# Forward pass of a multi-block attention network, 256 tokens of width 2048

A Trainium2 kernel in raw Bass, and a series of changes to it. Each change is traced through the code, then its result is given.

Python code fills one instruction queue per engine. `Eng.do` attaches an increment of that engine's semaphore and returns a (semaphore, count) token, and later instructions wait on such tokens. Weight units are loaded into eight raw slots, split by ScalarE and VectorE into a high and a low float32r part in four slots, and consumed by TensorE as three matmuls per product. Projections are generators that take PSUM banks from `bank()`, yield between units and hand their banks to an evacuation callback, so that adaLN sums, sine tables and attention heads can be emitted in between. One SBUF arena is reused under many names (`XN`, `SGM`, `QK`, `GBA`, `GBB`), and the tokens, together with each engine's in-order queue, order one use after another.

## The inputs

The reference program's inputs, by name, type and shape:

~~~text
x: float32 [1, 256, 2048]
c: float32 [1, 2048]
positions: int32 [1, 256]
ada_w: float32 [2, 2048, 6144]
ada_b: float32 [2, 6144]
norm_g: float32 [2, 2048]
ret_w_in: float32 [1, 2048, 12288]
ret_gn_g: float32 [1, 4096]
ret_w_out: float32 [1, 4096, 2048]
mla_w_in: float32 [1, 2048, 3136]
mla_q_norm_g: float32 [1, 512]
mla_w_uq: float32 [1, 512, 3072]
mla_kv_norm_g: float32 [1, 512]
mla_w_ukv: float32 [1, 512, 4096]
mla_w_out: float32 [1, 2048, 2048]
final_norm_g: float32 [2048]
attn_norm_gain_2: float32 [1, 2048]
w_in_2: float32 [1, 2048, 6160]
forget_bias_2: float32 [1, 16]
fox_out_gain_2: float32 [1, 1024]
dil_out_gain_2: float32 [1, 1024]
w_out_2: float32 [1, 2048, 2048]
ffn_norm_gain_2: float32 [1, 2048]
peer_query_2: float32 [1, 2048, 2048]
peer_sub_keys_2: float32 [1, 8, 2, 128, 128]
peer_down_2: float32 [1, 16384, 2048]
peer_up_2: float32 [1, 16384, 2048]
final_norm_gain_2: float32 [2048]
~~~

## The kernel

This version passes the check below. Parts that the changes do not touch are left out, as marked.

~~~python
from contextlib import ExitStack
import numpy as np
import concourse.bass as bass
from concourse import mybir
from concourse.alu_op_type import AluOpType as ALU
F = mybir.dt.float32
FR = mybir.dt.float32r
I32 = mybir.dt.int32
U32 = mybir.dt.uint32
ACT = mybir.ActivationFunctionType
AX = mybir.AxisListType
D = 2048
R = 4
NB = 8
NG = 8
EPS = 1e-6
TWO_PI_INV = 0.15915494309189535
C1 = 6.28125
C2 = 0.0019350051879882812
C3 = 3.0199157663e-07
MAGIC = 12582912.0
PI_IN = 3.1415925
K_ID, K_ONE, K_PM, K_PD, K_TRI = 0, 128, 256, 384, 512
K_CM, K_INV, K_IOTA = 640, 1024, 1026
K_DM, K_DC, K_DS = 1042, 1426, 1682
K_END = 1938
# ... lines 27 to 43 left out
    def both(mask, add):
        full = np.where(mask, add, np.float32(-1e30)).astype(np.float32)
        return np.concatenate([full[0:128, 0:128], full[128:256, :]], axis=1)
# ... lines 47 to 66 left out
    def __init__(self, ap):
        self.ap = ap
        self.free = []
def build(nc, A, out):
    ctx = ExitStack()
    with ctx:
        def sem(name):
            return ctx.enter_context(nc.semaphore(name))
        class Eng:
            def __init__(self, name):
                self.name, self.q, self.n, self.seen = name, [], 0, {}
                self.sem = sem("s_" + name)
            def wait(self, *toks):
                for t in toks:
                    if t is None:
                        continue
                    if isinstance(t, list):
                        self.wait(*t)
                        continue
                    s, v = t
                    if self.seen.get(id(s), 0) < v:
                        self.seen[id(s)] = v
                        self.q.append(lambda e, s=s, v=v: e.wait_ge(s, v))
            def do(self, fn, *toks):
                self.wait(*toks)
                self.n += 1
                self.q.append(lambda e: fn(e).then_inc(self.sem, 1))
                return (self.sem, self.n)
            def mute(self, fn, *toks):
                self.wait(*toks)
                self.q.append(fn)
            def dma(self, dst, src, s, *toks, **kw):
                self.wait(*toks)
                self.q.append(lambda e: e.dma_start(dst, src, **kw).then_inc(s.sem, 16))
                s.n += 16
                return (s.sem, s.n)
            def run(self, e):
                for fn in self.q:
                    fn(e)
        class DSem:
            def __init__(self, name):
                self.sem, self.n = sem(name), 0
        PE, V, S, G, SP = (Eng(n) for n in ("pe", "dve", "act", "pool", "sp"))
# ... lines 110 to 117 left out
        ps = ctx.enter_context(nc.psum_tensor("ps", [128, NB, 512], F))
        def at(off, *shape, of=arena):
            n = int(np.prod(shape))
            (lo, _), seg = next((k, v) for k, v in of.items() if k[0] <= off and off + n <= k[1])
            a = seg[:, off - lo:off - lo + n]
            if len(shape) == 2:
                a = a.rearrange("p (a b) -> p a b", a=shape[0])
            if len(shape) == 3:
                a = a.rearrange("p (a b c) -> p a b c", a=shape[0], b=shape[1])
            return a
        KB = 256
        X = at(0, 2, D)
        HT = (at(16 * KB, 16, 256, of=arena_r), at(32 * KB, 16, 256, of=arena_r))
        RAWS = 48 * KB
        HLS = 80 * KB
        YG = 112 * KB
        GBA = at(144 * KB, D)
        GBB = at(152 * KB, D)
        W = 160 * KB
        small = [192 * KB]
        def sm(*shape):
            off = small[0]
            small[0] += int(np.prod(shape))
            return at(off, *shape)
        cst = sm(K_DM)
        IDN = cst[:, K_ID:K_ID + 128]
        ONES = cst[:, K_ONE:K_ONE + 128]
        TRI = cst[:, K_TRI:K_TRI + 128]
        cosM, sinM = sm(256), sm(256)
        KR = sm(256)
        LBO = small[0]
        LB = [sm(384) for _ in range(2)]
        PTB = [sm(384) for _ in range(2)]
# ... lines 151 to 158 left out
        SQ = sm(2, 4)
# ... lines 160 to 162 left out
        def bank():
            n = 0
            while banks[turn[0] % NB].free is None:
                turn[0] += 1
                n += 1
                assert n < NB
            b = banks[turn[0] % NB]
            turn[0] += 1
            f, b.free = b.free, None
            return b, f
# ... lines 173 to 177 left out
        def send():
            while sent[0] < len(plan) and (sent[0] < 8 or sent[0] - 8 in raw_free):
# ... lines 180 to 184 left out
                sent[0] += 1
        def free_raw(i, *toks):
            raw_free[i] = list(toks)
            send()
        def split_next():
            while conv[0] < limit[0] and plan[conv[0]][0] != "w" and conv[0] in landed:
                if plan[conv[0]][0] == "ada":
                    ada_unit(conv[0], *plan[conv[0]][3])
                conv[0] += 1
            i = conv[0]
            j = hl_turn[0] % 4
            if i >= limit[0] or i not in landed or hl_free[j] is None:
                return False
            n = plan[i][1]
            raw = raws[i % 8][0][:, 0:n]
            hi, lo = parts[j][0][:, 0:n], parts[j][1][:, 0:n]
            r = S.do(lambda e: e.copy(hi, raw), landed[i], *hl_free[j])
            q = V.do(lambda e: e.tensor_tensor(lo, raw, hi.bitcast(F), ALU.subtract), r)
            hl_free[j] = None
            hl_turn[0] += 1
            split_of[i] = (hi, lo, [r, q], j)
            conv[0] += 1
            free_raw(i, q)
            return True
        def take_w():
            while plan[pos[0]][0] == "ada":
                pos[0] += 1
            i = pos[0]
            assert plan[i][0] == "w"
            while i not in split_of:
                assert split_next()
            hi, lo, toks, j = split_of[i]
            pos[0] += 1
            PE.wait(*toks)
            return hi, lo, j
        def give_w(j, tok):
            hl_free[j] = [tok]
            while split_next():
                pass
            given[0] += 1
            ada_sum(False)
        def rows(src, k0, nk, c, n):
            return src[k0:k0 + nk * 128, c:c + n].rearrange("(k p) n -> p k n", p=128)
        def unit(src, k0, c, n=512, nk=2):
            return lambda ap: [(ap[:, 0:nk * n].rearrange("p (k n) -> p k n", k=nk), rows(src, k0, nk, c, n))]
        ticks = []
        def addw(fns, n=1024):
            for fn in fns:
                plan.append(("w", n, fn, None))
                if ticks and sum(p[0] == "w" for p in plan) % 9 in (1, 3, 5, 7, 8):
                    plan.append(ticks.pop(0))
        def ada_entry(layer, g, u):
            return ("ada", 1024, unit(A["ada_w"][layer], u * 256, g * 512), (layer, g, u))
        def cols512(src, c, nu=8):
            for u in range(nu):
                addw([unit(src, u * 256, c)])
# ... lines 241 to 244 left out
        def qk_unit(h, u):
            def f(ap):
                v = ap.rearrange("p (k n) -> p k n", k=2)
                return [(v[:, :, 0:256], rows(ret_in, u * 256, 2, h * 256, 256)),
                        (v[:, :, 256:512], rows(ret_in, u * 256, 2, 2048 + h * 256, 256))]
            return f
        def head_units(src, c, hw, o, n):
            def part(a):
                def f(ap):
                    v = ap[:, 0:8 * n].rearrange("p (k h n) -> p k h n", k=2, h=4)
                    return [(v[:, k], src[(2 * a + k) * 128:(2 * a + k + 1) * 128, c:c + 4 * hw].rearrange(
                        "p (h n) -> p h n", h=4)[:, :, o:o + n]) for k in range(2)]
                return f
            return [part(0), part(1)]
        def kr_unit(a):
            def f(ap):
                v = ap.rearrange("p (k n) -> p k n", k=8)
                return [(v[:, :, j * 64:(j + 1) * 64], rows(mla_in, a * 1024, 8, 1024, 64)) for j in range(2)]
            return f
# ... lines 264 to 316 left out
        ROWA, ROWB = at(YG, 128), at(YG + 128, 128)
        PI, PF = at(W + 2560, 256), at(W + 2816, 256)
# ... lines 319 to 329 left out
        DTAB = at(W, 8, 256)
# ... lines 331 to 333 left out
        t_eps = V.do(lambda e: e.memset(epsc, EPS))
        def mm(o, l, r, start, stop):
            return lambda e: e.matmul(o, l, r, start=start, stop=stop)
        b, f = bank()
        PE.wait(t_c, t_r)
        PE.do(lambda e, b=b: e.transpose(b.ap[:, 0:104], ROWA[0:104, :], IDN[0:104, 0:104]), *f)
        t = PE.do(lambda e, b=b: e.transpose(b.ap[:, 128:256], ROWB, IDN))
        t_ca = V.do(lambda e, b=b: e.tensor_copy(colA, b.ap[:, 0:104]), t)
        t_cb = V.do(lambda e, b=b: e.tensor_copy(colB, b.ap[:, 128:256]), t)
        b.free = [t_cb]
        t_cact = S.do(lambda e: e.activation(cact, colA[:, 0:16], ACT.Silu), t_ca)
        t_trig = []
        def trig():
            t = V.do(lambda e: e.tensor_copy(PF, PI.bitcast(I32)), t_p)
            AN, KK, RR = (at(W + 3072 + 256 * i, 256) for i in range(3))
            RQ = [at(W + 3840 + 256 * i, 256) for i in range(4)]
            k = 0
            for j, (co, si) in enumerate(((cosR, sinR), (cosM, sinM))):
                t = V.do(lambda e, j=j: e.tensor_scalar(AN, PF, cst[:, K_INV + j:K_INV + j + 1], None, ALU.mult), t, t_c)
                yield
                for dst, sh in ((co, 0.25), (si, 0.0)):
                    q = RQ[k]
                    k += 1
                    t = V.do(lambda e, sh=sh: e.tensor_scalar(KK, AN, TWO_PI_INV, sh, ALU.mult, ALU.add), t)
                    yield
                    t = V.do(lambda e: e.tensor_scalar(KK, KK, MAGIC, None, ALU.add), t)
                    yield
                    t = V.do(lambda e: e.tensor_scalar(KK, KK, MAGIC, None, ALU.subtract), t)
                    yield
                    t = V.do(lambda e: e.scalar_tensor_tensor(out=RR, in0=KK, scalar=-C1, in1=AN, op0=ALU.mult, op1=ALU.add), t)
                    yield
                    t = V.do(lambda e: e.scalar_tensor_tensor(out=RR, in0=KK, scalar=-C2, in1=RR, op0=ALU.mult, op1=ALU.add), t)
                    yield
                    t = V.do(lambda e: e.scalar_tensor_tensor(out=RR, in0=KK, scalar=-C3, in1=RR, op0=ALU.mult, op1=ALU.add), t)
                    yield
                    if sh:
                        t = V.do(lambda e: e.tensor_scalar(RR, RR, 1.5707963267948966, None, ALU.add), t)
                        yield
                    t = V.do(lambda e, q=q: e.tensor_scalar(q, RR, PI_IN, -PI_IN, ALU.min, ALU.max), t)
                    yield
                    t_trig.append(S.do(lambda e, q=q, dst=dst: e.activation(dst, q, ACT.Sin), t))
                    yield
        acc_free, fin = [None, None], []
        t_mods = {}
        def turn_of(layer, g):
            return g // 4 if layer == 0 and g < 8 else g % 2
        def ada_unit(i, layer, g, u):
            j = turn_of(layer, g)
            first = layer == 0 and g < 8
            acc = [GBB[:, j * 512 + h * 1024:(j + 1) * 512 + h * 1024] for h in range(2)] + [GBA[:, j * 512:(j + 1) * 512]]
            ada_finish()
            if u == 0:
                if len(whole) > 1:
                    ada_sum(True)
                fin_prev[j] = [acc_free[j]] * 3
                used[j] = set()
            rs = fin_prev[j]
            for kc in range(2):
                k = u * 2 + kc
                w = raws[i % 8][0][:, kc * 512:(kc + 1) * 512]
                if first and k % 4 == 3:
                    o = acc[2] if k == 3 else GBA[:, 1024:1536]
                    r = G.do(lambda e, w=w, k=k, o=o: e.tensor_scalar(o, w, cact[:, k:k + 1], None, ALU.mult),
                             rs[2], landed[i], t_cact)
                    if k > 3:
                        r = G.do(lambda e, o=o: e.tensor_tensor(acc[2], acc[2], o, ALU.add), r)
                    rs[2] = r
                    continue
                h = k % 2
                if h not in used[j]:
                    used[j].add(h)
                    rs[h] = V.do(lambda e, w=w, k=k, h=h: e.tensor_scalar(acc[h], w, cact[:, k:k + 1], None, ALU.mult),
                                 rs[h], landed[i], t_cact)
                else:
                    rs[h] = V.do(lambda e, w=w, k=k, h=h: e.scalar_tensor_tensor(
                        out=acc[h], in0=w, scalar=cact[:, k:k + 1], in1=acc[h], op0=ALU.mult, op1=ALU.add), rs[h], landed[i])
            free_raw(i, *rs)
            if u == 7:
                whole.append((given[0], layer, g, acc, rs))
        def ada_sum(now):
            if whole and (now or given[0] >= whole[0][0] + 3):
                _, layer, g, acc, rs = whole.pop(0)
                j = turn_of(layer, g)
                b, f = bank()
                PE.wait(*f)
                PE.wait(*rs)
                for m in range(4):
                    ms_ = slice(m * 128, (m + 1) * 128)
                    PE.mute(mm(b.ap[:, m:m + 1], acc[0][:, ms_], ONES[:, 0:1], True, False))
                    if layer == 0 and g < 8:
                        PE.mute(mm(b.ap[:, m:m + 1], acc[2][:, ms_], ONES[:, 0:1], False, False))
                    t = PE.do(mm(b.ap[:, m:m + 1], acc[1][:, ms_], ONES[:, 0:1], False, True))
                acc_free[j] = t
                fin.append((layer, g, b, t))
        used, whole, given = {}, [], [0]
        fin_prev = [None, None]
        def ada_finish():
            while fin:
                layer, g, b, t = fin.pop(0)
                c = layer * 48 + g * 4
                r = V.do(lambda e, b=b, c=c: e.tensor_tensor(mod[:, c:c + 4], b.ap[:, 0:4], colB[:, c:c + 4], ALU.add), t, t_cb)
                b.free = [r]
                t_mods[(layer, g)] = r
        def gate_rows(layer, dst, DG, toks, *after):
            t = None
            for g in range(4):
                ts = []
                for j in range(4):
                    c = layer * 48 + 32 + 4 * g + j
                    ts.append(V.do(lambda e, j=j, c=c: e.tensor_scalar(DG[:, j, :], IDN, mod[:, c:c + 1], None, ALU.mult),
                                   t_mods[(layer, 8 + g)], t, *after))
                yield
                b, f = bank()
                PE.wait(*f)
                t = PE.do(mm(b.ap, ONES, DG.rearrange("p a b -> p (a b)"), True, True), *ts)
                r = S.do(lambda e, b=b, g=g: e.copy(dst[:, g * 512:(g + 1) * 512], b.ap), t, *after)
                b.free = [r]
            toks.append(r)
        def stat_of(src, n, col, junk, *after):
            t = S.do(lambda e: e.activation(junk, src, ACT.Square, scale=float(n) ** -0.5, accum_out=st[:, col:col + 1]), *after)
            t = S.do(lambda e: e.activation(st[:, col:col + 1], st[:, col:col + 1], ACT.Sqrt, bias=epsc), t, t_eps)
            return V.do(lambda e: e.reciprocal(st[:, col:col + 1], st[:, col:col + 1]), t)
        def turn_over(src, ks, dst, scale, bias, waits, after, tmp):
            res = {}
            used = [list(after), list(after)]
            for p in range(ks[0] // 2, ks[1] // 2):
                b, f = bank()
                PE.wait(*f)
                for t in range(2):
                    for j in range(2):
                        k = 2 * p + j
                        tt = PE.do(lambda e, b=b, j=j, t=t, k=k: e.transpose(
                            b.ap[:, j * 256 + t * 128:j * 256 + t * 128 + 128],
                            src[:, t, k * 128:(k + 1) * 128], IDN), waits(t, k))
                rs = []
                T = at(tmp + 512 * (p % 2), 512)
                for j in range(2):
                    k = 2 * p + j
                    o, i_ = T[:, j * 256:(j + 1) * 256], b.ap[:, j * 256:j * 256 + 256]
                    sc = scale[:, k:k + 1]
                    if p % 2 == 0:
                        if bias is None:
                            fn = lambda e, o=o, i_=i_, sc=sc: e.tensor_scalar(o, i_, sc, None, ALU.mult)
                        else:
                            fn = lambda e, o=o, i_=i_, sc=sc, bi=bias[:, k:k + 1]: e.tensor_scalar(
                                o, i_, sc, bi, ALU.mult, ALU.add)
                        rs.append(V.do(fn, tt, *used[0]))
                    else:
                        if bias is None:
                            fn = lambda e, o=o, i_=i_, sc=sc: e.activation(o, i_, ACT.Copy, scale=sc)
                        else:
                            fn = lambda e, o=o, i_=i_, sc=sc, bi=bias[:, k:k + 1]: e.activation(
                                o, i_, ACT.Identity, scale=sc, bias=bi)
                        rs.append(S.do(fn, tt, *used[1]))
                b.free = rs
                h, lo = (x[:, 2 * p:2 * p + 2, :].rearrange("p a b -> p (a b)") for x in dst)
                r = S.do(lambda e, h=h, T=T: e.copy(h, T), *rs, *after)
                q = V.do(lambda e, h=h, lo=lo, T=T: e.tensor_tensor(lo, T, h.bitcast(F), ALU.subtract), r, *rs)
                used[p % 2] = [q]
                res[2 * p] = res[2 * p + 1] = [r, q]
            return res
        def split(src, hi, lo, n, after):
            res = {}
            for i in range(0, n, 1024):
# ... lines 498 to 503 left out
        def norm(t_X, after, stat0=0, sums4=None):
            XN = at(YG, 2, D)
            rs = []
            for t in range(2):
                c = stat0 + t
                if sums4:
                    r = V.do(lambda e, t=t, c=c: e.tensor_reduce(st[:, c:c + 1], SQ[:, t, :], AX.X, ALU.add), *sums4)
                elif t == 0:
                    r = S.do(lambda e, t=t, c=c: e.activation(XN[:, t, :], X[:, t, :], ACT.Square, scale=float(D) ** -0.5,
                                                              accum_out=st[:, c:c + 1]), t_X, *after)
                else:
                    r = V.do(lambda e, t=t, c=c: e.tensor_tensor_reduce(XN[:, t, :], X[:, t, :], X[:, t, :], 1.0 / D, 0.0,
                                                                        ALU.mult, ALU.add, st[:, c:c + 1]), t_X, *after)
                rs.append(r)
            r = S.do(lambda e: e.activation(st[:, stat0:stat0 + 2], st[:, stat0:stat0 + 2], ACT.Sqrt, bias=epsc), *rs, t_eps)
            r = V.do(lambda e: e.reciprocal(st[:, stat0:stat0 + 2], st[:, stat0:stat0 + 2]), r)
            ws = {}
            for n in range(4):
                for t in range(2):
                    sl = slice(n * 512, (n + 1) * 512)
                    if t == 0:
                        ws[t, n] = V.do(lambda e, t=t, sl=sl: e.tensor_scalar(
                            XN[:, t, sl], X[:, t, sl], st[:, stat0 + t:stat0 + t + 1], None, ALU.mult), r, t_X)
                    else:
                        ws[t, n] = S.do(lambda e, t=t, sl=sl: e.activation(
                            XN[:, t, sl], X[:, t, sl], ACT.Copy, scale=st[:, stat0 + t:stat0 + t + 1]), r, t_X)
            return XN, lambda t, k: ws[t, k // 4]
        def norm_T(t_X, scale, bias, after, stat0=0, sums4=None):
            XN, ws = norm(t_X, after, stat0, sums4)
            return turn_over(XN, (0, 16), HT, scale, bias, ws, after, YG + 4096)
        def mod_scale(layer, t_mod, *after):
            c = layer * 48 + 16
            return V.do(lambda e: e.scalar_tensor_tensor(out=gs, in0=mod[:, c:c + 16], scalar=1.0,
                                                         in1=colA[:, 16 + 16 * layer:32 + 16 * layer],
                                                         op0=ALU.add, op1=ALU.mult), t_mod, t_ca, *after)
        t_ht = {}
        HX = (*HT, t_ht)
        def advance(i):
            limit[0] = i
            while split_next():
                pass
        def first_head(gens):
            advance(8)
            XN, ws = norm(t_x, [t_ca, t_cb])
            tg = trig()
            advance(16)
            prev = []
            for q in range(4):
                ada_sum(True)
                ada_sum(True)
                ada_finish()
                c = slice(4 * q, 4 * q + 4)
                t_gs = V.do(lambda e, c=c, q=q: e.scalar_tensor_tensor(
                    out=gs[:, c], in0=mod[:, 16 + 4 * q:20 + 4 * q], scalar=1.0, in1=colA[:, 16 + 4 * q:20 + 4 * q],
                    op0=ALU.add, op1=ALU.mult), t_mods[(0, q)], t_mods[(0, 4 + q)], t_ca)
                r = turn_over(XN, (4 * q, 4 * q + 4), HT, gs, mod[:, 0:16], ws, [t_gs, *prev], YG + 4096)
                t_ht.update(r)
                prev = r[4 * q] + r[4 * q + 2]
                if q == 3:
                    for _ in tg:
                        pass
                if q < 3:
                    for i, g in enumerate(gens):
                        advance(marks[q][i])
                        next(g)
                        for _ in range(4):
                            next(tg, None)
            limit[0] = len(plan)
        def three(o, l, r, start, stop):
            (lh, ll), (rh, rl) = l, r
            ops = ((lh, rh), (lh, rl), (ll, rh))
            for i, (a, c) in enumerate(ops):
                fn = (lambda e, a=a, c=c, i=i: e.matmul(o, a, c, start=start and i == 0, stop=stop and i == 2,
                                                        skip_group_check=True))
                if stop and i == 2:
                    return PE.do(fn)
                PE.mute(fn)
        def chunk(x, kc):
            if len(x) > 2:
                PE.wait(*x[2][kc])
        def g_proj_T(x, evac, units=4, nk=4, ms=4):
            bs = []
            for p in range((ms + 1) // 2):
                b, f = bank()
                PE.wait(*f)
                bs.append(b)
            wd, nk = ms * 128, nk // 2
            for u in range(2 * units):
                hi, lo, j = take_w()
                for k in range(nk):
                    chunk(x, u * nk + k)
                for m in range(ms):
                    o = bs[m // 2].ap[:, (m % 2) * 256:(m % 2) * 256 + 256]
                    for k in range(nk):
                        c = k * wd + m * 128
                        kc = u * nk + k
                        last = u == 2 * units - 1 and k == nk - 1
                        tt = three(o, (hi[:, c:c + 128], lo[:, c:c + 128]), (x[0][:, kc, :], x[1][:, kc, :]),
                                   m % 2 == 0 and kc == 0, last)
                        if last and m == 1:
                            t0 = tt
                        if k == nk - 1 and m == ms - 1 and not last:
                            tt = mark()
                give_w(j, tt)
                if u % 2 and u < 2 * units - 1:
                    yield
            for p, b in enumerate(bs):
                b.free = evac(p, b, t0 if p == 0 and ms > 2 else tt)
            yield
        def mark():
            fn = PE.q.pop()
            return PE.do(fn)
        def g_proj_tok(x, evac, units=4):
# ... lines 617 to 640 left out
            yield
        def run(g):
            for _ in g:
                pass
        o = W + 2560
        QK = at(o, 4, 256)
        T1, T2 = at(o + 1024, 2, 256), at(o + 1536, 2, 256)
        VV = at(o + 2048, 2, 512)
        SD = at(o + 3072, 384)
        SG = at(o + 3456, 4, 256)
        YN = at(o + 4480, 2, 512)
        assert 2560 + 5504 <= 32 * KB
        YT = at(YG, 32, 256)
        def bc2(a):
            return a.unsqueeze(1).broadcast_to([128, 2, 256])
# ... lines 656 to 691 left out
            def ev(t, b, tt):
                vs.append(S.do(lambda e: e.copy(VV[:, t, :], b.ap), tt))
                return [vs[-1]]
            def ev_g(p, b, tt):
                sg.append(S.do(lambda e: e.activation(
                    SG[:, 2 * p:2 * p + 2, :].rearrange("p a b -> p (a b)"), b.ap, ACT.Silu), tt, *state["yt"]))
                return [sg[-1]]
# ... lines 699 to 743 left out
        YS = (at(16 * KB, 32, 256, of=arena_r), at(W, 32, 256, of=arena_r))
        def flat(x):
            return x.rearrange("p a b -> p (a b)")
        t_sp = split(flat(YT), flat(YS[0]), flat(YS[1]), 8192, state["yt"])
        def project_out(y, nk, gate, t_gate, t_X):
            OT = at(YG, 2, 512)
            last, sq = [None, None], []
            for n in range(4):
                def ev(t, b, tt, n=n):
                    xs = X[:, t, n * 512:(n + 1) * 512]
                    if gate is None:
                        q = r = V.do(lambda e: e.tensor_tensor(xs, b.ap, xs, ALU.add), tt, *t_X)
                    else:
                        gg = gate[:, n * 512:(n + 1) * 512]
                        q = V.do(lambda e: e.tensor_tensor(OT[:, t, :], b.ap, gg, ALU.mult), tt, t_gate, last[t], *t_X)
                        r = V.do(lambda e: e.tensor_tensor(xs, OT[:, t, :], xs, ALU.add), q)
                    sq.append(S.do(lambda e: e.activation(at(YG + 1024 + 512 * t, 512), xs, ACT.Square, scale=float(D) ** -0.5,
                                                          accum_out=SQ[:, t, n:n + 1]), r, *t_X))
                    last[t] = r
                    return [q]
# ... lines 764 to 773 left out
        HX = (*HT, t_ht)
        gates = gate_rows(1, GBB, at(W, 4, 128), t_gate1, t_X)
        SGM = at(YG, 16, 256)
        CT = (at(YG + 4096, 8, 256, of=arena_r), at(YG + 6144, 8, 256, of=arena_r))
        QN = [at(W + 1024 * i, 4, 256) for i in range(2)]
        KN = [at(W + 2048 + 1024 * i, 4, 256) for i in range(2)]
        VM = [at(W + 4096 + 1024 * i, 2, 512) for i in range(2)]
        QR = [at(W + 6144 + 512 * i, 2, 256) for i in range(2)]
        CTOK = GBA.rearrange("p (t n) -> p t n", t=2)
        RAW = at(144 * KB, 512)
        RT = [at(144 * KB + 512 + 512 * i, 512) for i in range(2)]
        cs = []
        for part in range(2):
            def ev(t, b, tt, part=part):
                d = CTOK[:, t, part * 512:(part + 1) * 512]
                c = 4 + 2 * part + t
                r = stat_of(b.ap, 512, c, d, tt, t_w_end)
                cs.append(V.do(lambda e: e.tensor_scalar(d, b.ap, st[:, c:c + 1], None, ALU.mult), r))
                return [cs[-1]]
            for i, _ in enumerate(g_proj_tok(HX, ev)):
                if part or i == 2:
                    next(gates, None)
        sgt = {}
        def gate_ev(g):
            def ev(p, b, tt):
                m = 4 * g + 2 * p
                r = S.do(lambda e: e.activation(flat(SGM[:, m:m + 2, :]), b.ap, ACT.Silu), tt)
                sgt[m] = sgt[m + 1] = r
                return [r]
            return ev
        run(gates)
        t_gate, = t_gate1
        run(g_proj_T(HX, gate_ev(0)))
        def rotate(b, m, dst, perm, co, si, tt, raw, rt, sc, after):
            n = 256 * m
            def v(x):
                return x[:, 0:n].rearrange("p (a b) -> p a b", a=m)
            def bc(x):
                return x.unsqueeze(1).broadcast_to([128, m, 256])
            r = S.do(lambda e: e.copy(raw[:, 0:n], b.ap[:, 0:n]), tt, *after)
            p = PE.do(mm(b.ap[:, 0:n], perm, raw[:, 0:n], True, True), r)
            a = V.do(lambda e: e.tensor_tensor(v(rt[0]), v(raw), bc(co), ALU.mult), r, *after)
            c = V.do(lambda e: e.tensor_tensor(v(rt[1]), v(b.ap), bc(si), ALU.mult), p)
            if sc is None:
                return V.do(lambda e: e.tensor_tensor(dst, rt[0][:, 0:n], rt[1][:, 0:n], ALU.add), a, c)
            c = V.do(lambda e: e.tensor_tensor(rt[0][:, 0:n], rt[0][:, 0:n], rt[1][:, 0:n], ALU.add), a, c)
            return V.do(lambda e: e.tensor_scalar(dst, rt[0][:, 0:n], sc, None, ALU.mult), c)
        PMm = cst[:, K_PM:K_PM + 128]
        t_ct = turn_over(CTOK, (0, 8), CT, colA[:, 80:88], None, lambda t, k: cs[2 * (k // 4) + t], [t_w_end, t_gate], W)
        def ev(p, b, tt):
            t_krs.append(rotate(b, 1, KR, PMm, cosM, sinM, tt, RAW, RT, None, t_ct[7]))
            return [t_krs[-1]]
        t_krs = []
        run(g_proj_T(HX, ev, units=1, nk=16, ms=1))
        for g in range(1, 4):
            run(g_proj_T(HX, gate_ev(g)))
        rot = [t_krs[0]]
        got = {}
        def group(g, free):
            a = g % 2
            ts = got[g] = []
            def e_q(p, b, tt):
                ts.append(S.do(lambda e: e.copy(flat(QN[a][:, 2 * p:2 * p + 2, :]), b.ap), tt, *free, *t_ct[7]))
                return [ts[-1]]
            def e_r(p, b, tt):
                rot[0] = rotate(b, 2, flat(QR[a]), PMm, cosM, sinM, tt, RAW, RT, None, [rot[0], *free])
                ts.append(rot[0])
                return [rot[0]]
            def e_k(p, b, tt):
                ts.append(V.do(lambda e: e.tensor_copy(flat(KN[a][:, 2 * p:2 * p + 2, :]), b.ap), tt, *free))
                return [ts[-1]]
            def e_v(t, b, tt):
                ts.append(S.do(lambda e: e.copy(VM[a][:, t, :], b.ap), tt, *free))
                return [ts[-1]]
            PE.wait(*t_ct[5], *t_ct[7])
            ck = (CT[0][:, 4:8, :], CT[1][:, 4:8, :])
            yield from g_proj_T(CT, e_q, units=1)
            yield from g_proj_T(CT, e_r, units=1, ms=2)
            yield from g_proj_T(ck, e_k, units=1)
            yield from g_proj_tok(ck, e_v, units=1)
        run(group(0, []))
        CM = cst[:, K_CM:K_CM + 384]
        def soft(i, b, tt, mask, scale, t_old):
            L = LB[i % 2]
# ... lines 858 to 860 left out
            for t, (c0, c1) in enumerate(((0, 128), (128, 384))):
                rr.append(V.do(lambda e, c0=c0, c1=c1, t=t: e.tensor_tensor_reduce(
                    L[:, c0:c1], b.ap[:, c0:c1], mask[:, c0:c1], -scale, 3e38, ALU.add, ALU.min,
                    mn[:, j, t:t + 1]), tt, *t_old))
            for t, (c0, c1) in enumerate(((0, 128), (128, 384))):
# ... lines 866 to 871 left out
        def flip(i, waits, t_old):
            b, f = bank()
            PE.wait(*f)
            L = LB[i % 2]
# ... lines 876 to 884 left out
        ISQ = float(192 ** -0.5)
        nxt = None
        for i in range(16 + 2):
# ... lines 888 to 908 left out
            if i >= 2:
# ... lines 910 to 913 left out
                PT = PTB[h % 2]
                vm = VM[(h // 4) % 2]
                v0, v1 = (vm[:, t, (h % 4) * 128:(h % 4 + 1) * 128] for t in range(2))
                PE.mute(mm(b.ap[:, 0:128], v0, PT[:, 0:128], True, True))
                PE.mute(mm(b.ap[:, 128:256], v0, PT[:, 128:256], True, False))
                tt = PE.do(mm(b.ap[:, 128:256], v1, PT[:, 256:384], False, True))
                r = V.do(lambda e, b=b, h=h: e.tensor_tensor(SGM[:, h, :], b.ap[:, 0:256], SGM[:, h, :], ALU.mult), tt, sgt[h])
                b.free = [r]
                og[h] = (tt, r)
            if i % 4 == 1 and 1 <= i and i // 4 + 1 < 4:
                nxt = group(i // 4 + 1, [og[i - 2][0]] if i >= 4 else [])
                next(nxt)
            elif nxt is not None and i < 16:
                for _ in range(2):
                    next(nxt, None)
                if i % 4 == 3:
                    run(nxt)
                    nxt = None
        OS = (at(16 * KB, 16, 256, of=arena_r), at(32 * KB, 16, 256, of=arena_r))
        t_sp = split(flat(SGM), flat(OS[0]), flat(OS[1]), 4096, [og[15][1]])
        t_fg = G.dma(GBA, A["final_norm_g"].partition_broadcast(128), DSem("dfg"), og[15][1], rot[0])
        t_X, sq = project_out((*OS, t_sp), 16, GBB, t_gate, [t_X, *t_sp[15]])
        r = V.do(lambda e: e.tensor_reduce(st[:, 10:12], SQ, AX.X, ALU.add), *sq)
        r = S.do(lambda e: e.activation(st[:, 10:12], st[:, 10:12], ACT.Sqrt, bias=epsc), r)
        r = V.do(lambda e: e.reciprocal(st[:, 10:12], st[:, 10:12]), r)
        sq = []
        for n in range(4):
            for t in range(2):
                xs = X[:, t, n * 512:(n + 1) * 512]
                t_X = V.do(lambda e, t=t, n=n, xs=xs: e.scalar_tensor_tensor(
                    out=xs, in0=xs, scalar=st[:, 10 + t:11 + t], in1=GBA[:, n * 512:(n + 1) * 512],
                    op0=ALU.mult, op1=ALU.mult), r, t_fg)
                sq.append(S.do(lambda e, t=t, n=n, xs=xs: e.activation(
                    at(YG + 1024 + 512 * t, 512), xs, ACT.Square, scale=float(D) ** -0.5,
                    accum_out=SQ[:, t, n:n + 1]), t_X, *sq[-2:-1]))
        t_ht = norm_T(t_X, colA[:, 48:64], None, sq, 12, sq)
        HX = (*HT, t_ht)
        d2 = DSem("d2")
        DM, DC, DS = GBA[:, 0:384], GBA[:, 384:640], GBA[:, 640:896]
        t_d2 = G.dma(GBA[:, 0:896], A["table"][:, K_DM:K_END], d2, t_X)
        O = at(YG, 2, D)
        FV, DV = at(YG + 4096, 2, 1024), at(YG + 6144, 2, 1024)
        FQ, FK, DQ, DK = (at(W + i * 2048, 8, 256) for i in range(4))
        RAW2 = at(152 * KB, 512)
        RT2 = [at(152 * KB + 512 + 512 * i, 512) for i in range(2)]
        LF, LA, LM = (at(152 * KB + 1536 + 32 * i, 2, 16) for i in range(3))
        CTT, NCT = at(144 * KB + 896, 256), at(144 * KB + 1152, 256)
        b, f = bank()
        PE.wait(*f)
        b2, f = bank()
        PE.wait(*f)
        lb = [b, b2]
        for u in range(2):
            hi, lo, j = take_w()
            for t in range(2):
                for k in range(8):
# ... lines 970 to 972 left out
                    tt = three(lb[t].ap[:, 0:16], (HT[0][:, kc, ts_], HT[1][:, kc, ts_]),
                               (hi[:, k * 16:(k + 1) * 16], lo[:, k * 16:(k + 1) * 16]), kc == 0, kc == 15)
            give_w(j, tt if tt else mark())
        for t in range(2):
            r = V.do(lambda e, t=t: e.tensor_tensor(LF[:, t, :], lb[t].ap[:, 0:16], fb, ALU.add), tt, t_fb, t_X)
            lb[t].free = [r]
        r2 = V.do(lambda e: e.scalar_tensor_tensor(out=LA, in0=LF, scalar=-1.0, in1=LF, op0=ALU.mult, op1=ALU.min), r)
        r3 = V.do(lambda e: e.tensor_scalar(LM, LF, 0.0, None, ALU.min), r)
        r2 = S.do(lambda e: e.activation(LA, LA, ACT.Exp), r2)
        r2 = S.do(lambda e: e.activation(LA, LA, ACT.Ln, bias=1.0), r2)
        t_lf = V.do(lambda e: e.tensor_tensor(LF, LM, LA, ALU.subtract), r2, r3)
        fq_done, dq_done = [], []
        def copy_T(dst, g, sc, done):
            def f(p, b, tt):
                c = 4 * g + 2 * p
                d = flat(dst[:, c:c + 2, :])
                done.append(S.do(lambda e: e.mul(d, b.ap, sc) if sc else e.copy(d, b.ap), tt, t_X, *t_ht[15]))
                return [done[-1]]
            return f
        ro = [t_X]
        PDm = cst[:, K_PD:K_PD + 128]
        def dil_T(dst, g, sc):
            def f(p, b, tt):
                c = 4 * g + 2 * p
                ro[0] = rotate(b, 2, flat(dst[:, c:c + 2, :]), PDm, DC, DS, tt, RAW2, RT2, sc, [ro[0], t_d2])
                dq_done.append(ro[0])
                return [ro[0]]
            return f
        def copy_tok(dst, g, done):
            def f(t, b, tt):
                done.append(S.do(lambda e: e.copy(dst[:, t, g * 512:(g + 1) * 512], b.ap), tt, *t_ht[15]))
                return [done[-1]]
            return f
        for g in range(2):
            run(g_proj_T(HX, copy_T(FQ, g, 0.125, fq_done)))
        for g in range(2):
            run(g_proj_T(HX, copy_T(FK, g, None, fq_done)))
        for g in range(2):
            run(g_proj_tok(HX, copy_tok(FV, g, fq_done)))
        b, f = bank()
        PE.wait(*f)
        PE.wait(t_lf)
        PE.mute(mm(b.ap[0:16, 0:128], LF[:, 0, :], TRI, True, True))
        PE.mute(mm(b.ap[0:16, 128:256], LF[:, 0, :], ONES, True, False))
        tt = PE.do(mm(b.ap[0:16, 128:256], LF[:, 1, :], TRI, False, True))
        r1 = V.do(lambda e, b=b: e.tensor_copy(CTT[0:16, :], b.ap[0:16, 0:256]), tt)
        r2 = V.do(lambda e, b=b: e.tensor_scalar(NCT[0:16, :], b.ap[0:16, 0:256], -1.0, None, ALU.mult), tt)
        b.free = [r2]
        PE.wait(r1, r2, *fq_done)
        def dil_work():
            for g in range(2):
                yield from g_proj_T(HX, dil_T(DQ, g, 0.125))
            for g in range(2):
                yield from g_proj_T(HX, dil_T(DK, g, None))
            for g in range(2):
                yield from g_proj_tok(HX, copy_tok(DV, g, dq_done))
        def heads(qT, kT, vt, col0, mask, fox, items, t_first):
            fl, sm_, pv = {}, {}, {}
            ob = None
            for i in range(16 + 2):
# ... lines 1033 to 1053 left out
                if i >= 2:
# ... lines 1055 to 1058 left out
                    PT = PTB[h % 2]
# ... lines 1060 to 1072 left out
        run(items)
        PE.wait(*dq_done)
        t_o2 = heads(DQ, DK, DV, 1024, DM, False, iter(()), [t_d2])
        ns = {}
# ... lines 1077 to 1087 left out
        HN = at(YG, 2, D)
        QT = at(YG + 4096, 16, 256)
        t_ht = norm_T(t_X, colA[:, 64:80], None, sq, 20, sq)
        HX = (*HT, t_ht)
# ... lines 1092 to 1094 left out
        KT = at(W, 16, 128)
        JUNK = at(16 * KB, D)
        pz = [W + 2048]
        def pt(*shape):
            o = pz[0]
            pz[0] += int(np.prod(shape))
            return at(o, *shape)
        SC, CA, EQ = pt(D), pt(4, 256), pt(64, 16)
        VAL, IDX, IDF = pt(16, 16), pt(16, 16), pt(16, 16)
        WK = GBA[:, 768:1024]
        TV, TC = pt(8, 16), pt(128)
        II = [GBA[:, 0 + 128 * i:128 + 128 * i] for i in range(2)]
        IF = [GBA[:, 256 + 128 * i:384 + 128 * i] for i in range(2)]
        EF = [GBA[:, 512 + 128 * i:640 + 128 * i] for i in range(2)]
        EI = [pt(128) for _ in range(2)]
        GT = [pt(8, 16) for _ in range(2)]
        HD = [pt(128) for _ in range(2)]
        GS = pt(8)
# ... lines 1113 to 1115 left out
        assert plan[ki][0] == "raw"
        PE.wait(landed[ki], landed[ki + 1])
        pos[0] += 1
        kt = []
# ... lines 1120 to 1131 left out
        IOTA = cst[:, K_IOTA:K_IOTA + 16]
# ... lines 1133 to 1210 left out
        def selects():
            yield from select(0, None)
            yield from select(1, t_gt[0])
        sel = selects()
        for g in range(4):
            def ev(p, b, tt, g=g):
                c = 4 * g + 2 * p
                kt.append(S.do(lambda e: e.copy(flat(QT[:, c:c + 2, :]), b.ap), tt, *t_ht[15]))
                return [kt[-1]]
# ... lines 1220 to 1282 left out
_INS = ["x", "c", "positions", "ada_w", "ada_b", "norm_g", "ret_w_in", "ret_gn_g", "ret_w_out", "mla_w_in",
# ... lines 1284 to 1286 left out
def kernel(**inputs):
# ... lines 1288 to 1294 left out
    for name, a in every.items():
        arrays[f"in_{name}"] = a
        A[name] = nc.dram_tensor(f"in_{name}", a.shape, mybir.dt.from_np(a.dtype), kind="ExternalInput").ap()
    out = nc.dram_tensor("out_0", (1, 256, D), F, kind="ExternalOutput").ap()
# ... lines 1299 to 1302 left out
~~~

## The check

Each version is built for the chip and then run in the instruction-level simulator with its race detector on. The run must end, and the outputs must be finite and agree with the reference within bounds. A version can fail by a data race (a PSUM bank conflict among them), a semaphore race, a deadlock, NaN or inf, wrong values, a read of memory that it has not written, or a refusal by the build. The simulator fills memory that was never written with NaN and refuses most reads of bytes that still belong to an earlier tile.

## Change 1, to the kernel above

~~~diff
--- before.py
+++ after.py
@@ -350,55 +350,36 @@
             k = 0
             for j, (co, si) in enumerate(((cosR, sinR), (cosM, sinM))):
                 t = V.do(lambda e, j=j: e.tensor_scalar(AN, PF, cst[:, K_INV + j:K_INV + j + 1], None, ALU.mult), t, t_c)
-                yield
                 for dst, sh in ((co, 0.25), (si, 0.0)):
                     q = RQ[k]
                     k += 1
                     t = V.do(lambda e, sh=sh: e.tensor_scalar(KK, AN, TWO_PI_INV, sh, ALU.mult, ALU.add), t)
-                    yield
                     t = V.do(lambda e: e.tensor_scalar(KK, KK, MAGIC, None, ALU.add), t)
-                    yield
                     t = V.do(lambda e: e.tensor_scalar(KK, KK, MAGIC, None, ALU.subtract), t)
-                    yield
                     t = V.do(lambda e: e.scalar_tensor_tensor(out=RR, in0=KK, scalar=-C1, in1=AN, op0=ALU.mult, op1=ALU.add), t)
-                    yield
                     t = V.do(lambda e: e.scalar_tensor_tensor(out=RR, in0=KK, scalar=-C2, in1=RR, op0=ALU.mult, op1=ALU.add), t)
-                    yield
                     t = V.do(lambda e: e.scalar_tensor_tensor(out=RR, in0=KK, scalar=-C3, in1=RR, op0=ALU.mult, op1=ALU.add), t)
-                    yield
                     if sh:
                         t = V.do(lambda e: e.tensor_scalar(RR, RR, 1.5707963267948966, None, ALU.add), t)
-                        yield
                     t = V.do(lambda e, q=q: e.tensor_scalar(q, RR, PI_IN, -PI_IN, ALU.min, ALU.max), t)
-                    yield
                     t_trig.append(S.do(lambda e, q=q, dst=dst: e.activation(dst, q, ACT.Sin), t))
-                    yield
         acc_free, fin = [None, None], []
         t_mods = {}
         def turn_of(layer, g):
             return g // 4 if layer == 0 and g < 8 else g % 2
         def ada_unit(i, layer, g, u):
             j = turn_of(layer, g)
-            first = layer == 0 and g < 8
-            acc = [GBB[:, j * 512 + h * 1024:(j + 1) * 512 + h * 1024] for h in range(2)] + [GBA[:, j * 512:(j + 1) * 512]]
+            acc = [GBB[:, j * 512 + h * 1024:(j + 1) * 512 + h * 1024] for h in range(2)]
             ada_finish()
             if u == 0:
                 if len(whole) > 1:
                     ada_sum(True)
-                fin_prev[j] = [acc_free[j]] * 3
+                fin_prev[j] = [acc_free[j], acc_free[j]]
                 used[j] = set()
             rs = fin_prev[j]
             for kc in range(2):
                 k = u * 2 + kc
                 w = raws[i % 8][0][:, kc * 512:(kc + 1) * 512]
-                if first and k % 4 == 3:
-                    o = acc[2] if k == 3 else GBA[:, 1024:1536]
-                    r = G.do(lambda e, w=w, k=k, o=o: e.tensor_scalar(o, w, cact[:, k:k + 1], None, ALU.mult),
-                             rs[2], landed[i], t_cact)
-                    if k > 3:
-                        r = G.do(lambda e, o=o: e.tensor_tensor(acc[2], acc[2], o, ALU.add), r)
-                    rs[2] = r
-                    continue
                 h = k % 2
                 if h not in used[j]:
                     used[j].add(h)
@@ -407,7 +388,7 @@
                 else:
                     rs[h] = V.do(lambda e, w=w, k=k, h=h: e.scalar_tensor_tensor(
                         out=acc[h], in0=w, scalar=cact[:, k:k + 1], in1=acc[h], op0=ALU.mult, op1=ALU.add), rs[h], landed[i])
-            free_raw(i, *rs)
+            free_raw(i, rs[0], rs[1])
             if u == 7:
                 whole.append((given[0], layer, g, acc, rs))
         def ada_sum(now):
@@ -416,12 +397,10 @@
                 j = turn_of(layer, g)
                 b, f = bank()
                 PE.wait(*f)
-                PE.wait(*rs)
+                PE.wait(rs[0], rs[1])
                 for m in range(4):
                     ms_ = slice(m * 128, (m + 1) * 128)
                     PE.mute(mm(b.ap[:, m:m + 1], acc[0][:, ms_], ONES[:, 0:1], True, False))
-                    if layer == 0 and g < 8:
-                        PE.mute(mm(b.ap[:, m:m + 1], acc[2][:, ms_], ONES[:, 0:1], False, False))
                     t = PE.do(mm(b.ap[:, m:m + 1], acc[1][:, ms_], ONES[:, 0:1], False, True))
                 acc_free[j] = t
                 fin.append((layer, g, b, t))
@@ -545,7 +524,6 @@
         def first_head(gens):
             advance(8)
             XN, ws = norm(t_x, [t_ca, t_cb])
-            tg = trig()
             advance(16)
             prev = []
             for q in range(4):
@@ -559,15 +537,12 @@
                 r = turn_over(XN, (4 * q, 4 * q + 4), HT, gs, mod[:, 0:16], ws, [t_gs, *prev], YG + 4096)
                 t_ht.update(r)
                 prev = r[4 * q] + r[4 * q + 2]
-                if q == 3:
-                    for _ in tg:
-                        pass
                 if q < 3:
                     for i, g in enumerate(gens):
                         advance(marks[q][i])
                         next(g)
-                        for _ in range(4):
-                            next(tg, None)
+                        if (q, i) == (1, 0):
+                            trig()
             limit[0] = len(plan)
         def three(o, l, r, start, stop):
             (lh, ll), (rh, rl) = l, r
~~~

The change drops the GpSimd partial accumulator so that VectorE sums every adaLN chunk, and emits `trig` in one call instead of in interleaved steps. Two things are to be checked: whether every reuse of the `trig` scratch from `W + 2560` and every read of the sine and cosine tables is ordered after `t_trig`, and whether `rs[0]` and `rs[1]` cover all reads of each raw slot.

`trig` appends its whole chain after the second advance of `gens[0]`. The first copy waits on `t_p`, each VectorE step on the token before it, and the four Sin inputs have four `RQ` slots. `QK`, `T1`, `T2` and `VV` overlay this scratch and are filled by projection callbacks. `g_proj_T` yields after u = 1, 3 and 5 and calls `evac` after u = 7. Only four split slots exist (`hl_turn[0] % 4`), and with two or more generators in `gens` more than four units are taken between `trig` and that one, so its split instructions queue behind `trig` on ScalarE and VectorE. `PE.wait(*toks)` reaches past `trig`, and the evacuations wait on `tt`. In `rotate`, the table reads follow `r`, a ScalarE count beyond all four Sins; the readers of `cosR` and `sinR` are in lines left out, but the kernel before the change emitted the last Sins no earlier.

With `k = u * 2 + kc`, `h = k % 2` equals `kc`. The raw slot of an adaLN unit is read twice: its first half sets `rs[0]`, its second `rs[1]`, and `free_raw(i, rs[0], rs[1])` names both. Sixteen chunks give eight per accumulator, and the two matmuls add `acc[0]` and `acc[1]` after both tokens.

Verdict: it passes the check.

Result: the version passed the check.

## Change 2, to the kernel above

~~~diff
--- before.py
+++ after.py
@@ -217,7 +217,12 @@
             pos[0] += 1
             PE.wait(*toks)
             return hi, lo, j
+        late = []
+        def flush():
+            while late:
+                late.pop(0)()
         def give_w(j, tok):
+            flush()
             hl_free[j] = [tok]
             while split_next():
                 pass
@@ -804,25 +809,31 @@
         run(gates)
         t_gate, = t_gate1
         run(g_proj_T(HX, gate_ev(0)))
-        def rotate(b, m, dst, perm, co, si, tt, raw, rt, sc, after):
+        def rotate(b, m, dst, perm, co, si, tt, raw, rt, sc, t_raw, after, done):
             n = 256 * m
             def v(x):
                 return x[:, 0:n].rearrange("p (a b) -> p a b", a=m)
             def bc(x):
                 return x.unsqueeze(1).broadcast_to([128, m, 256])
-            r = S.do(lambda e: e.copy(raw[:, 0:n], b.ap[:, 0:n]), tt, *after)
-            p = PE.do(mm(b.ap[:, 0:n], perm, raw[:, 0:n], True, True), r)
-            a = V.do(lambda e: e.tensor_tensor(v(rt[0]), v(raw), bc(co), ALU.mult), r, *after)
-            c = V.do(lambda e: e.tensor_tensor(v(rt[1]), v(b.ap), bc(si), ALU.mult), p)
-            if sc is None:
-                return V.do(lambda e: e.tensor_tensor(dst, rt[0][:, 0:n], rt[1][:, 0:n], ALU.add), a, c)
-            c = V.do(lambda e: e.tensor_tensor(rt[0][:, 0:n], rt[0][:, 0:n], rt[1][:, 0:n], ALU.add), a, c)
-            return V.do(lambda e: e.tensor_scalar(dst, rt[0][:, 0:n], sc, None, ALU.mult), c)
+            r = S.do(lambda e: e.copy(raw[:, 0:n], b.ap[:, 0:n]), tt, *t_raw)
+            def rest():
+                w = after()
+                p = PE.do(mm(b.ap[:, 0:n], perm, raw[:, 0:n], True, True), r)
+                a = V.do(lambda e: e.tensor_tensor(v(rt[0]), v(raw), bc(co), ALU.mult), r, *w)
+                c = V.do(lambda e: e.tensor_tensor(v(rt[1]), v(b.ap), bc(si), ALU.mult), p)
+                if sc is None:
+                    t = V.do(lambda e: e.tensor_tensor(dst, rt[0][:, 0:n], rt[1][:, 0:n], ALU.add), a, c)
+                else:
+                    c = V.do(lambda e: e.tensor_tensor(rt[0][:, 0:n], rt[0][:, 0:n], rt[1][:, 0:n], ALU.add), a, c)
+                    t = V.do(lambda e: e.tensor_scalar(dst, rt[0][:, 0:n], sc, None, ALU.mult), c)
+                b.free = [t]
+                done(t)
+            late.append(rest)
+            return None
         PMm = cst[:, K_PM:K_PM + 128]
         t_ct = turn_over(CTOK, (0, 8), CT, colA[:, 80:88], None, lambda t, k: cs[2 * (k // 4) + t], [t_w_end, t_gate], W)
         def ev(p, b, tt):
-            t_krs.append(rotate(b, 1, KR, PMm, cosM, sinM, tt, RAW, RT, None, t_ct[7]))
-            return [t_krs[-1]]
+            return rotate(b, 1, KR, PMm, cosM, sinM, tt, RAW, RT, None, t_ct[7], lambda: t_ct[7], t_krs.append)
         t_krs = []
         run(g_proj_T(HX, ev, units=1, nk=16, ms=1))
         for g in range(1, 4):
@@ -836,9 +847,11 @@
                 ts.append(S.do(lambda e: e.copy(flat(QN[a][:, 2 * p:2 * p + 2, :]), b.ap), tt, *free, *t_ct[7]))
                 return [ts[-1]]
             def e_r(p, b, tt):
-                rot[0] = rotate(b, 2, flat(QR[a]), PMm, cosM, sinM, tt, RAW, RT, None, [rot[0], *free])
-                ts.append(rot[0])
-                return [rot[0]]
+                def done(t):
+                    rot[0] = t
+                    ts.append(t)
+                return rotate(b, 2, flat(QR[a]), PMm, cosM, sinM, tt, RAW, RT, None, [rot[0], *free],
+                              lambda: [rot[0], *free], done)
             def e_k(p, b, tt):
                 ts.append(V.do(lambda e: e.tensor_copy(flat(KN[a][:, 2 * p:2 * p + 2, :]), b.ap), tt, *free))
                 return [ts[-1]]
@@ -954,7 +967,7 @@
         O = at(YG, 2, D)
         FV, DV = at(YG + 4096, 2, 1024), at(YG + 6144, 2, 1024)
         FQ, FK, DQ, DK = (at(W + i * 2048, 8, 256) for i in range(4))
-        RAW2 = at(152 * KB, 512)
+        RAW2 = [at(152 * KB, 512), at(144 * KB + 1408, 512)]
         RT2 = [at(152 * KB + 512 + 512 * i, 512) for i in range(2)]
         LF, LA, LM = (at(152 * KB + 1536 + 32 * i, 2, 16) for i in range(3))
         CTT, NCT = at(144 * KB + 896, 256), at(144 * KB + 1152, 256)
@@ -989,14 +1002,18 @@
                 done.append(S.do(lambda e: e.mul(d, b.ap, sc) if sc else e.copy(d, b.ap), tt, t_X, *t_ht[15]))
                 return [done[-1]]
             return f
-        ro = [t_X]
+        ro, turns = [t_X], [0]
         PDm = cst[:, K_PD:K_PD + 128]
         def dil_T(dst, g, sc):
             def f(p, b, tt):
                 c = 4 * g + 2 * p
-                ro[0] = rotate(b, 2, flat(dst[:, c:c + 2, :]), PDm, DC, DS, tt, RAW2, RT2, sc, [ro[0], t_d2])
-                dq_done.append(ro[0])
-                return [ro[0]]
+                def done(t):
+                    ro.append(t)
+                    dq_done.append(t)
+                k = turns[0] % 2
+                turns[0] += 1
+                return rotate(b, 2, flat(dst[:, c:c + 2, :]), PDm, DC, DS, tt, RAW2[k], RT2, sc, [t_X, *dq_done[-1 - k:]],
+                              lambda: [ro[-1], t_d2], done)
             return f
         def copy_tok(dst, g, done):
             def f(t, b, tt):
~~~

The change defers everything in `rotate` after its raw copy to the next `give_w` through `late`, and gives the dilated heads two raw buffers. Two things are to be checked: whether each `rest` is flushed before its result is needed and before `bank()` runs out of banks, and whether each `RAW2` buffer, including `144 * KB + 1408`, is free of pending accesses when the raw copy rewrites it.

`rotate` returns None, so `bank()` skips that bank until `rest` sets `b.free = [t]`, and `give_w` opens with `flush()`. The `KR` rest is emitted in the next gate projection, before `rot = [t_krs[0]]`. That of `e_r` comes in the projection for `e_k`, and the last dilated pair in the `DV` projection, before `PE.wait(*dq_done)`. Two deferred banks and a new projection's two are held together only until its first `give_w`: four of `NB = 8`. `mark()` runs before `give_w`, so it never pops a matmul of `rest`.

`RAW2[1]` covers `GBA` columns 1408 to 1920. `NCT` ends at 1408, the table at 896, and the last reader of the gain there is the scaling behind `t_X`. Turns come in pairs, k = 0 and 1, and each projection flushes the previous pair before its own evacuations. `dq_done[-1 - k:]` therefore includes the newest finished turn. That VectorE count follows `a`, which read the raw buffer, and `c`, which waited on `p`, the TensorE reader. `t_d2` still guards `a`, the first table read.

Verdict: it passes the check.

Result: the version passed the check.

## Change 3, on top of change 1

~~~diff
--- before.py
+++ after.py
@@ -523,9 +523,9 @@
                 pass
         def first_head(gens):
             advance(8)
-            XN, ws = norm(t_x, [t_ca, t_cb])
+            XN, ws = norm(t_x, t_trig)
             advance(16)
-            prev = []
+            prev = t_trig
             for q in range(4):
                 ada_sum(True)
                 ada_sum(True)
@@ -541,8 +541,6 @@
                     for i, g in enumerate(gens):
                         advance(marks[q][i])
                         next(g)
-                        if (q, i) == (1, 0):
-                            trig()
             limit[0] = len(plan)
         def three(o, l, r, start, stop):
             (lh, ll), (rh, rl) = l, r
~~~

The change removes the `trig()` call from the loop in `first_head`, and uses `t_trig` as the `after` tokens of `norm` and as the initial `prev`. Two things are to be checked: whether `trig` is still emitted so that `cosR`, `sinR`, `cosM` and `sinM` are written before being read, and whether `XN` overwrites `ROWA` and `ROWB` at `YG` only after their transposes, without `t_ca` and `t_cb`.

The removed lines in the loop held the call `trig()`. Defining `trig` appends nothing to `V.q` or `S.q`; only its body emits the four `ACT.Sin` activations whose `dst` are `cosR`, `sinR`, `cosM` and `sinM`. `t_trig` starts as `[]` and stays empty, so passing it to `norm` and to `prev` adds no token and emits no instruction. `rotate` later multiplies `v(raw)` by `bc(co)`, with `co` = `cosM` for `KR`. Those are 256 columns that `sm(256)` reserved and that no instruction has filled. Its waits are all satisfied; what is missing is the data. No other printed line writes `cosR` or `sinR` either, so the first use of any table reads unwritten SBUF.

At `YG`, `t_ca` waits on `t`, the token of the second transpose, and transposes complete in program order. ScalarE waited on `t_ca` for `cact`, and VectorE waited on `t` for `colA`. Both engines write `XN` later in their queues, so `ROWA` and `ROWB` have been read by then. This place holds without the two tokens; the unwritten tables stop the run.

Verdict: it reads memory that it has not written, or goes out of bounds.

Result: the version read memory that it had not written, or went out of bounds.

~~~text
RuntimeError: Attempt to read data for sbuf tensor s160_58 (id: 15) accessed memory that's uninitialized
~~~
